# A change to a kernel

A Trainium2 kernel in raw Bass. Each change is traced through the code before it is run; then its result is given, and at the end why.

## The inputs

From the reference program:

~~~python
D_MODEL = 1024
BATCH = 1
SEQ = 256
DEPTH = 2
D_FF = 2816
FFN_RESIDUAL_SCALE = 0.5
EPS = 1e-6
BLOCK_Q = 128
A_WIDTH = 512
A_CONV = 3
B_WIDTH = 512
B_CONV = 31
C_HEADS = 4
C_QK_DIM = 64
C_V_DIM = 2 * C_QK_DIM
C_QK_WIDTH = C_HEADS * 2 * C_QK_DIM
C_V_WIDTH = C_HEADS * C_V_DIM
D_HEADS = 8
D_HEAD_DIM = 64
D_WIDTH = D_HEADS * D_HEAD_DIM
N_BRANCHES = 4
IN_SPLITS = (A_WIDTH, A_WIDTH, A_WIDTH,
             2 * B_WIDTH,
             C_QK_WIDTH, C_QK_WIDTH, C_V_WIDTH,
             D_WIDTH, D_WIDTH, D_WIDTH, D_HEADS,
             N_BRANCHES * D_MODEL)
IN_WIDTH = sum(IN_SPLITS)
GRID_W = 64
ROPE_THETA = 10000.0
HEAD_DIM = 64
BLOCK = 128
WINDOW = 128
A_HEADS = 6
A_KV_HEADS = 2
B_HEADS = 6
B_KV_HEADS = 2
C_NOPE = 64
C_ROPE = 32
C_V = 64
C_Q_RANK = 192
C_KV_RANK = 128
A_W = A_HEADS * HEAD_DIM
A_KV_W = A_KV_HEADS * HEAD_DIM
B_W = B_HEADS * HEAD_DIM
B_KV_W = B_KV_HEADS * HEAD_DIM
C_W = C_HEADS * C_V
MIX_W = A_W + B_W + C_W
IN_COLS = 2656
def setup_inputs(seed=0):
    out = dict(first_inputs(seed))
    for name, value in second_inputs(seed + 1).items():
        if name != "x":
            out[name + "_2"] = value
    return out
def setup_inputs(seed=0):
    import zlib
    import numpy as np
    out = dict(_drawn_inputs(seed))
    spreads = {}
    factors = {'b_conv_b': 2.764,
     'b_ln_b': 5.746,
     'c_lam_k2': 8.0,
     'norm_g_2': 8.0,
     'a_q_norm_2': 8.0,
     'a_k_norm_2': 8.0,
     'b_sink_2': 8.0,
     'c_q_norm_2': 8.0,
     'c_kv_norm_2': 8.0,
     'final_g_2': 2.676}
    for name, (base, spread) in spreads.items():
        noise = np.random.default_rng([zlib.crc32(name.encode()), seed]).standard_normal(out[name].shape)
        drawn = base * np.exp(spread * noise) if base else spread * noise
        out[name] = __import__('jax').numpy.asarray(drawn.astype(out[name].dtype))
    for name, factor in factors.items():
        out[name] = (out[name] * factor).astype(out[name].dtype)
    return out
~~~

## The kernel

This version passes the check below. Parts that the changes do not touch are left out, as marked.

~~~python
from contextlib import ExitStack
import numpy as np
import concourse.bass as bass
from concourse import mybir
ALU = mybir.AluOpType
ACT = mybir.ActivationFunctionType
AX = mybir.AxisListType.X
F32 = mybir.dt.float32
F32R = mybir.dt.float32r
BF16 = mybir.dt.bfloat16
P = 128
T = 256
NT = T // P
D = 1024
KD = D // P
FF = 2816
EPS = 1e-6
DEPTH = 2
HID = 512
KH = HID // P
CW = 2048
RING = 3
SLOTS = 5
AHEAD = 3
GF = T
NG = FF // GF
A_CONV = 3
B_CONV = 31
MASKED = -1e30
FFN_CH = 3 * NG
COLS_CH = 23
MERGE_CH = 24
WO_CH = 4
AT_FFN1 = 0
AT_COLS = AT_FFN1 + FFN_CH
AT_MERGE = AT_COLS + COLS_CH
AT_WO = AT_MERGE + MERGE_CH
AT_FFN2 = AT_WO + WO_CH
LAYER_CH = AT_FFN2 + FFN_CH
BLOCK1_CH = DEPTH * LAYER_CH
Z_AQ, Z_AK, Z_AV, Z_CQ, Z_CKV, Z_CKR, Z_BQ, Z_BK, Z_BV, Z_W = 0, 384, 512, 640, 832, 960, 992, 1376, 1504, 1632
Z_CHUNKS = [192, 192, 256, 192, 160, 192, 192, 256]
assert sum(Z_CHUNKS) == Z_W
Z_CH = len(Z_CHUNKS)
AT_UQ = Z_CH + 2
AT_UKV = AT_UQ + 1
GATES = (Z_CH, Z_CH + 1, AT_UKV + 1, AT_UKV + 2)
AT_WOUT = GATES[-1] + 1
LAYER2_CH = AT_WOUT + 4
STREAM_CH = BLOCK1_CH + DEPTH * LAYER2_CH
TOTAL_CH = STREAM_CH + RING
UQ_W, UKV_W, QR = 384, 512, 192
# ... lines 53 to 65 left out
CST = {}
# ... lines 67 to 70 left out
CST_W = _at
CST2 = CST["win"][0]
COLS = (14, 15, 0, 2, 1, 3, 22, 4, 5, 6, 7, 8, 9, 10, 11, 12, 13, 16, 17, 18, 19, 20, 21)
BRANCH = (0, 2, 3, 1)
V_PAIRS = (14, 20)
Z_PAIRS = {"lat": (3, 4), "aq": (0, 1), "kv": (2, 7), "bq": (5, 6)}
HCOLS = (("lat", 0), ("lat", 1), ("aq", 0), ("aq", 1), ("uq", 0), ("ukv", 0), ("kv", 0), ("kv", 1), ("bq", 0), ("bq", 1),
         ("gate", 3), ("gate", 0), ("gate", 1), ("gate", 2))
OUT_ORDER = (3, 0, 1, 2)
# ... lines 80 to 96 left out
LOAD = load_order()
def pair_at(g):
    return 0 if g == 0 else FFN_CH - 5 if g == NG - 1 else 3 * g - 1
# ... lines 100 to 118 left out
        for p, (name, half) in enumerate(HCOLS):
# ... lines 120 to 123 left out
WIDE = wide_chunks()
def wide_count(c):
    return sum(1 for x in WIDE if x <= c and WIDE[x][2] == 0)
def landed_counts():
    totals, counts = [0] * SLOTS, []
    for c in range(STREAM_CH):
        totals[c % SLOTS] += 32 if c in WIDE else 16
        counts.append(totals[c % SLOTS])
    return counts
LANDED = landed_counts()
GROUPS1 = 8
WARM = 18
COLS_V = (2, 3, 6, 7)
COLS_TAKEN = tuple(i for i in COLS if i not in COLS_V and i != 20)
def mix_steps():
    pe, act, dve = [], [], []
    def at(engine, slots, kind, numbers=None):
        for n, slot in zip(numbers or range(len(slots)), slots):
            engine.append((slot, kind, n))
    chunks = [("cols", i) for i in COLS]
    for b in range(4):
        for half in range(2):
            chunks += [("gate", (b, half, 0)), ("gate", (b, half, 1)), ("out", (b, half))]
    for slot, (kind, n) in enumerate(chunks):
        for half in range(2):
# ... lines 149 to 203 left out
MIX_PE, MIX_ACT, MIX_DVE = mix_steps()
COLS_A = tuple(i for i in COLS if i not in COLS_V)
HYB_V = tuple(i for name, i in HCOLS if name == "gate")
HYB_A = tuple((name, t) for name, i in HCOLS if name != "gate" and i == 0 for t in range(NT))
def chunk_width(c):
    if c in WIDE:
        return 4 * (WIDE[c][3] + WIDE[c][4])
    i = LOAD[c] - BLOCK1_CH
    if i < 0:
        return CW
    i %= LAYER2_CH
    if i < Z_CH:
        return KD * Z_CHUNKS[i]
    return {AT_UQ: 2 * UQ_W, AT_UKV: UKV_W}.get(i, CW)
FORGET_CH = tuple(l * LAYER_CH + AT_COLS + COLS.index(22) for l in range(DEPTH))
GROUPS2 = 8
TAKES = tuple((p, t) for p, (name, i) in enumerate(HCOLS) for t in range(NT) if name in ("uq", "ukv") or name in Z_PAIRS and i)
def hybrid_steps():
    pe, act, dve = [], [], []
    def at(engine, slots, kind, numbers=None):
        for n, slot in zip(numbers or range(len(slots)), slots):
            engine.append((slot, kind, n))
# ... lines 226 to 262 left out
HYB_PE, HYB_ACT, HYB_DVE = hybrid_steps()
def steps_before(steps, step, kind):
    return sum(1 for x in steps[:steps.index(step)] if x[0] == kind)
def program(nc, stream, x_in, pre_gain, post_gain, par1, par2, cst_in, out):
    ctx = ExitStack()
    with ctx:
        def sb(name, shape, dt=F32):
            return ctx.enter_context(nc.sbuf_tensor(name, shape, dt))
        def sem(name):
            return ctx.enter_context(nc.semaphore(name))
        whi = sb("whi", [P, SLOTS, CW], F32R)
        at = nc.sbuf_base
        sb("slots", [P, SLOTS, CW])
        raw = nc.alloc_sbuf_tensor_at("raw", [P, SLOTS, CW], F32, offset=at)
        wlo = nc.alloc_sbuf_tensor_at("wlo", [P, SLOTS, CW], F32R, offset=at)
        h = sb("h", [P, NT, D])
        xs = sb("xs", [P, 2, KD, T], F32R)
        xhi, xlo = xs[:, 0], xs[:, 1]
        mix = sb("mix", [P, 11456])
        at = nc.sbuf_base
        yar = sb("yar", [P, 6, KH * T], F32R)
        probT_b = nc.alloc_sbuf_tensor_at("probT_b", [P, 8, P], F32, offset=at)
        thb = sb("thb", [P, 1024])
        tmp = sb("tmp", [P, 1024])
        prob = sb("prob", [P, 4, T])
        probT = sb("probT", [P, 8, P])
        gpre = sb("gpre", [P, D])
        gpost = sb("gpost", [P, D])
        par = sb("par", [P, max(PAR1_W, PAR2_W)])
        p1, p2 = par[:, 0:PAR1_W], par[:, 0:PAR2_W]
        cst = sb("cst", [P, CST2])
        rq = sb("rq", [P, NT, 10])
        rs = sb("rs", [P, NT, 10])
        rtmp = sb("rtmp", [P, NT, 10])
        ropeg = sb("ropeg", [P, NT, 256])
        epst = sb("epst", [P, 8])
        halft = sb("halft", [P, 8])
        both = sb("both", [P, 8])
        small = sb("small", [P, 2, 32])
        bst = sb("bst", [P, NT, 8])
        lamb = sb("lamb", [P, 8])
        ps = ctx.enter_context(nc.psum_tensor("ps", [P, 8, 512], F32))
        def area(a, n):
            return mix[:, a:a + n]
# ... lines 307 to 312 left out
        PB = T + B_CONV - 1
        PA = T + A_CONV - 1
# ... lines 315 to 319 left out
        qk = area(5240, 4096).rearrange("p (w m t) -> p w m t", w=4, m=KH)
        xn = area(5240, 2048).rearrange("p (t n) -> p t n", t=NT)
        pad_a = area(9336 - KH * PA, KH * PA).rearrange("p (m t) -> p m t", m=KH)
        vtok = area(9336, 2048).rearrange("p (w t n) -> p w t n", w=2, t=NT)
# ... lines 324 to 331 left out
        def first_cut(part, half):
            return part[:, 0, :].rearrange("p (j k n) -> p j k n", j=2, k=4)[:, :, 2 * half:2 * half + 2, :]
        def yview(i):
            return yar[:, i, :].rearrange("p (m t) -> p m t", m=KH)
# ... lines 336 to 350 left out
        def cs(name):
            a, b = CST[name]
            return cst[:, a:b] if b <= CST2 else cst[:, a - CST2 + P:b - CST2 + P]
# ... lines 354 to 358 left out
        def pr1(name):
            a, b = PAR1[name]
            return p1[:, a:b]
        def pr2(name):
            a, b = PAR2[name]
            return p2[:, a:b]
        def acc(t):
            return ps[:, 4 + 2 * t:6 + 2 * t, :].rearrange("p a n -> p (a n)")
        score1 = ps[:, 4:6, :].rearrange("p m (i k) -> p i m k", i=2)
        def bank(b):
            return ps[:, b, :]
        def banks(b, n):
            return ps[:, b:b + n, :].rearrange("p a n -> p (a n)")
# ... lines 372 to 379 left out
        cst_in_s = sem("cst_in")
        ident_in = sem("ident_in")
        x_in_s = [sem(f"x_in{t}") for t in range(NT)]
        gpre_in = sem("gpre_in")
        gpost_in = sem("gpost_in")
        par_in = sem("par_in")
        setup = sem("setup")
        h_ready = sem("h_ready")
        sq_done = sem("sq_done")
        rq_ready = sem("rq_ready")
        rs_ready = sem("rs_ready")
        xn_ready = sem("xn_ready")
        acc_done = sem("acc_done")
        xt_done = sem("xt_done")
        xhi_done = sem("xhi_done")
        x_ready = sem("x_ready")
        gsum_done = sem("gsum_done")
        silu_done = sem("silu_done")
        prod_done = sem("prod_done")
# ... lines 399 to 453 left out
        cum = nc.dram_tensor("cum", (DEPTH, 8 * T), F32, kind="Internal").ap()
        block = ctx.enter_context(nc.Block())
        def gates_of(part, s):
            return part[:, s, :].rearrange("p (k n) -> p k n", k=KD)
        def layer1(l):
            return l * LAYER_CH
        def layer2(l):
            return BLOCK1_CH + l * LAYER2_CH
        def cols_taken(eng, l, i):
            if i in COLS_V:
                eng.wait_ge(evac_v, l * len(COLS_V) + COLS_V.index(i) + 1)
            else:
                eng.wait_ge(evac_a, l * len(COLS_A) + COLS_A.index(i) + 1)
        def hyb_taken(eng, l, name, i):
            if name == "gate":
                eng.wait_ge(evac_v, l * len(HYB_V) + (DEPTH * len(COLS_V) + HYB_V.index(i) + 1))
            else:
                eng.wait_ge(evac_a, l * len(HYB_A) + (DEPTH * len(COLS_A) + HYB_A.index((name, i)) + 1))
        def group1(g):
            w, hp = g // 4, g % 2
            return w, (g % 4 // 2 if w == 0 else 1 - g % 4 // 2), hp
        def group(g):
            if g < 2:
                return 2, g
            return (g - 2) // 3, (g - 2) % 3
        def item(q, e):
            return 64 * (e // 2), (2 if q == 2 else e % 2), (e % 2 if q == 2 else q)
        def flip2(j):
            return (2, 3, 0, 1)[j // 2], j % 2
        def hyb_free(eng, l, p, b):
            users = [x for x in range(p) if HCOLS[x][0] != "gate" or x % 2 == b]
            if users:
                name, i = HCOLS[users[-1]]
                hyb_taken(eng, l, name, i if name == "gate" else b)
        def score2(g):
            return ps[:, 4:6, :].rearrange("p a (e k) -> p (a e) k", e=2)
        def prob2(g):
            return (prob, gpost[:, :].rearrange("p (e k) -> p e k", e=4))[g % 2]
        def probT2(g):
            return (probT, probT_b)[g % 2]
        def acc_bank(X, t):
            return 4 * t if X >= 3 * DEPTH else 4 + 2 * t
        def turn_bank(X, t):
            return 6 - 4 * t if X > 3 * DEPTH else 4 + 2 * t
        def merged_bank(half, t):
            return (6, 0)[half] + t
        def hbuf(g):
            return 2 if g == NG - 1 else g % 2
        def products(f, g):
            return f * (NG + 1) + g + 2
        def acc_complete(eng, X, ch, t, n):
            if t and n:
                chunk_used(eng, ch)
            else:
                eng.wait_ge(acc_done, X * 3 + (2 * t + n + 1))
        def chunk_used(eng, ch):
            eng.wait_ge(used, ch + 1)
        @block.sync
        def _(sp):
            sp.dma_start(h[:, 0, :], x_in[0]).then_inc(x_in_s[0], 16)
            sp.dma_start(gpre[:, :], pre_gain[0].partition_broadcast(P)).then_inc(gpre_in, 16)
            sp.dma_start(h[:, 1, :], x_in[1]).then_inc(x_in_s[1], 16)
            for half in range(2):
# ... lines 517 to 534 left out
            for t in range(NT):
                for hf in range(2):
                    half = slice(hf * 512, (hf + 1) * 512)
                    sp.wait_ge(xn_ready, 16 * DEPTH + 2 * t + hf + 1)
                    sp.dma_start(out[t][:, half], xn[:, t, half]).then_inc(out_done, 16)
            sp.wait_ge(out_done, 16 * 2 * NT)
        @block.gpsimd
        def _(pool):
            pool.memset(epst[:, :], EPS)
            pool.memset(halft[:, :], -0.5)
            pool.drain()
            def rsqrt(i, n, w, t, add=True, at=0):
                pool.wait_ge(rq_ready, i * 2 + (n + 1))
                if add:
                    pool.tensor_tensor(rtmp[:, t, at:at + w], rq[:, t, at:at + w], epst[:, 0:w], ALU.add)
                    pool.drain()
                pool.tensor_tensor(rs[:, t, at:at + w], rtmp[:, t, at:at + w], halft[:, 0:w], ALU.pow).then_inc(rs_ready, 1)
            def pair(i, w, add=True, at=0):
                for t in range(NT):
                    rsqrt(i, t, w, t, add, at)
            def norms(i):
                for t in range(NT):
                    rsqrt(i + t, 0, 1, t, False)
                    rsqrt(i + t, 1, 1, t, False)
            pair(0, 1, False)
            for l in range(DEPTH):
                norms(l * 8 + 1)
                rsqrt(l * 8 + 3, 0, 4, 0)
                rsqrt(l * 8 + 3, 1, 4, 1)
                pair(l * 8 + 4, 1, False)
                norms(l * 8 + 5)
                norms(l * 8 + 7)
            for l in range(DEPTH):
                pair(l * 3 + (8 * DEPTH + 1), 2, True, 8)
                pair(l * 3 + (8 * DEPTH + 2), 8, False)
                pair(l * 3 + (8 * DEPTH + 3), 1, False)
        @block.scalar
        def _(act):
            A = act.activation
            def split(ch):
                if ch >= STREAM_CH:
                    return
                s = ch % SLOTS
                act.wait_ge(landed[s], LANDED[ch])
                if ch in FORGET_CH:
                    A(gates_of(whi, s)[:, :, 0:8], gates_of(raw, s)[:, :, 0:8], ACT.Copy).then_inc(hi_ready, 1)
                    return
                w = chunk_width(ch)
                A(whi[:, s, 0:w], raw[:, s, 0:w], ACT.Copy).then_inc(hi_ready, 1)
            def square(src, t, n, col):
                A(tmp[:, n * 512:(n + 1) * 512], src, ACT.Square, scale=1.0 / 32,
                  accum_out=rq[:, t, col + n:col + n + 1]).then_inc(sq_done, 1)
                act.drain()
            def squares_acc(X, ch, t, n):
                acc_complete(act, X, ch - 1, t, n)
                square(bank(acc_bank(X, t) + n), t, n, 0)
            def squares_h(X, t):
                for n in range(2):
                    act.wait_ge(h_ready, X * 4 + (2 * t + n + 1))
                    square(h[:, t, n * 512:(n + 1) * 512], t, n, 2)
            def turned(X, t):
                for hf in range(2):
                    act.wait_ge(xt_done, X * 4 + (2 * t + hf + 1))
                    A(xhi[:, 4 * hf:4 * hf + 4, t * P:(t + 1) * P],
                      bank(turn_bank(X, t) + hf).rearrange("p (k n) -> p k n", k=4), ACT.Copy).then_inc(xhi_done, 1)
            def gains(X):
                act.dma_start(gpre[:, :], pre_gain[X + 1].partition_broadcast(P)).then_inc(gpre_in, 16)
                if X < 3 * DEPTH:
                    act.dma_start(gpost[:, :], post_gain[X].partition_broadcast(P)).then_inc(gpost_in, 16)
            def boundary(X, ch, post, last=False):
                split(ch)
                if post:
                    split(ch + 1)
                    squares_acc(X, ch, 0, 0)
                    squares_acc(X, ch, 0, 1)
                squares_h(X, 0)
                if post:
                    squares_acc(X, ch, 1, 0)
                else:
                    split(ch + 1)
                if not last:
                    turned(X + 1, 0)
                if post:
                    squares_acc(X, ch, 1, 1)
                squares_h(X, 1)
                if not last:
                    split(ch + 2)
                    turned(X + 1, 1)
                    gains(X + 1)
            def ffn(ch, f):
                def silu_of(g):
                    act.wait_ge(gsum_done, f * (NG - 1) + g)
                    act.wait_ge(prod_done, products(f, g - 1))
                    A(silu, gate_sum, ACT.Silu).then_inc(silu_done, 1)
                def hidden(g):
                    act.wait_ge(prod_done, products(f, g))
                    A(hhi[hbuf(g)].rearrange("p m t -> p (m t)"), prod, ACT.Copy).then_inc(hhi_done, 1)
# ... lines 632 to 651 left out
            for t in range(NT):
                act.wait_ge(x_in_s[t], 16)
                for n in range(2):
                    square(h[:, t, n * 512:(n + 1) * 512], t, n, 2)
            for half in range(2):
                if half:
# ... lines 658 to 662 left out
            split(2)
            act.dma_start(gpost[:, :], post_gain[0].partition_broadcast(P)).then_inc(gpost_in, 16)
            act.dma_start(cst[:, P:CST2], cst_in[:, P:CST2]).then_inc(cst_in_s, 16)
            act.dma_start(gpre[:, :], pre_gain[1].partition_broadcast(P)).then_inc(gpre_in, 16)
            for l in range(DEPTH):
                ch = layer1(l)
                if l:
                    act.wait_ge(h_ready, (l * 3 - 1) * 4 + 1)
                act.dma_start(p1, par1[l]).then_inc(par_in, 16)
                ffn(ch + AT_FFN1, l * 2)
                boundary(l * 3, ch + AT_COLS, True)
                def merged_high(half):
                    for t in range(NT):
                        act.wait_ge(mt_done, l * 4 + (2 * half + t + 1))
                        A(mhi[:, half * 4:half * 4 + 4, t * P:(t + 1) * P],
                          bank(merged_bank(half, t)).rearrange("p (k n) -> p k n", k=4), ACT.Copy,
                          scale=0.5).then_inc(mh_done, 1)
                act.wait_ge(lam_prod, l + 1)
                A(lamb[:, 2:4], lamb[:, 0:2], ACT.Exp).then_inc(lam_exp, 1)
                for kind, n in MIX_ACT:
# ... lines 683 to 720 left out
                    elif kind == "gate":
# ... lines 722 to 724 left out
                        for t in range(NT):
                            if t == 0:
                                act.wait_ge(wide_done, wide_count(c))
                            else:
                                chunk_used(act, c)
                            A(thb[:, t * 512:(t + 1) * 512], bank(1 - t), ACT.Tanh, scale=0.5).then_inc(th_ready, 1)
                    elif kind == "m_turn":
                        merged_high(0)
# ... lines 733 to 777 left out
                    elif kind == "o_norm":
                        t = n
                        act.wait_ge(o_read, l * 8 + (2 * t + 2))
                        for e in range(4):
                            ins = A(tmp[:, e * P:(e + 1) * P], otok[:, t, e * P:(e + 1) * P], ACT.Square, scale=128.0 ** -0.5,
                                    accum_out=rq[:, t, e:e + 1])
                        ins.then_inc(rq_ready, 1)
                        act.drain()
                    elif kind == "flip":
# ... lines 787 to 798 left out
            for l in range(DEPTH):
                ch = layer2(l)
                X = l + 3 * DEPTH
                if l:
                    act.wait_ge(h_ready, (X - 1) * 4 + 1)
                    act.dma_start(p2, par2[l]).then_inc(par_in, 16)
                for step in HYB_ACT:
# ... lines 806 to 840 left out
                    elif kind == "l_square":
                        for t in range(NT):
# ... lines 843 to 845 left out
                            A(tmp[:, 704:832], z[:, t, Z_CKV:Z_CKR], ACT.Square, scale=128.0 ** -0.5,
                              accum_out=rq[:, t, 9:10]).then_inc(rq_ready, 1)
                            act.drain()
                    elif kind == "o_copy":
# ... lines 850 to 871 left out
                    elif kind == "exp":
# ... lines 873 to 881 left out
                        for e in range(ne):
                            ins = A(prob2(g)[:, e, :], src[:, e, :], ACT.Exp, bias=small[:, g % 2, e:e + 1],
                                    scale=0.125 if br < 2 else 96.0 ** -0.5, accum_out=small[:, g % 2, 4 + e:5 + e])
                        ins.then_inc(exp_done, 1)
                    elif kind == "copy":
# ... lines 887 to 893 left out
                    elif kind == "o_high":
# ... lines 895 to 897 left out
                        A(mhi[:, m0:m1, :], gT[:, m0:m1, :], ACT.Copy).then_inc(oh_done, 1)
                boundary(X, ch + LAYER2_CH, False, l == DEPTH - 1)
        @block.vector
        def _(dve):
            TT, TS, STT = dve.tensor_tensor, dve.tensor_scalar, dve.scalar_tensor_tensor
            def split(ch):
                if ch >= STREAM_CH:
                    return
                s = ch % SLOTS
                dve.wait_ge(hi_ready, ch + 1)
                if ch in FORGET_CH:
                    TT(gates_of(whi, s)[:, :, 8:16], gates_of(raw, s)[:, :, 0:8], gates_of(whi, s)[:, :, 0:8].bitcast(F32),
                       ALU.subtract).then_inc(lo_v, 1)
                    return
                w = chunk_width(ch)
                TT(wlo[:, s, 0:w], raw[:, s, 0:w], whi[:, s, 0:w].bitcast(F32), ALU.subtract).then_inc(lo_v, 1)
            def mean_square(n, t, col):
                dve.wait_ge(sq_done, n)
                STT(out=rtmp[:, t, 0:1], in0=rq[:, t, col:col + 1], scalar=EPS, in1=rq[:, t, col + 1:col + 2], op0=ALU.add,
                    op1=ALU.add).then_inc(rq_ready, 1)
            def normed(t, n):
                dve.wait_ge(rs_ready, n)
                for hf in range(2):
                    half = slice(hf * 512, (hf + 1) * 512)
                    STT(out=xn[:, t, half], in0=h[:, t, half], scalar=rs[:, t, 0:1], in1=gpre[:, half],
                        op0=ALU.mult, op1=ALU.mult).then_inc(xn_ready, 1)
            def low(X, t, hf):
                dve.wait_ge(xhi_done, X * 4 + (2 * t + hf + 1))
                sl = (slice(None), slice(4 * hf, 4 * hf + 4), slice(t * P, (t + 1) * P))
                TT(xlo[sl], bank(turn_bank(X, t) + hf).rearrange("p (k n) -> p k n", k=4), xhi[sl].bitcast(F32),
                   ALU.subtract).then_inc(x_ready, 1)
            def boundary(X, i, q, ch, share=None, last=False):
                split(ch)
                if share:
                    split(ch + 1)
                    dve.wait_ge(gpost_in, X * 16 + 16)
                dve.wait_ge(gpre_in, X * 16 + 32)
                for t in range(NT):
                    for n in range(2):
                        half = slice(n * 512, (n + 1) * 512)
                        if share:
                            if n:
                                mean_square(q + (4 * t + 2), t, 0)
                            else:
                                dve.wait_ge(sq_done, q + (4 * t + 1))
                            STT(out=thb[:, half], in0=bank(acc_bank(X, t) + n), scalar=share, in1=gpost[:, half], op0=ALU.mult,
                                op1=ALU.mult)
                        else:
                            acc_complete(dve, X, ch - 1, t, n)
                            TT(h[:, t, half], bank(acc_bank(X, t) + n), h[:, t, half], ALU.add).then_inc(h_ready, 1)
                        if t and not last and not (share and n):
                            low(X + 1, 0, n)
                    dve.drain()
                    if share:
                        dve.wait_ge(rs_ready, i * 2 + (2 * t + 1))
                        for n in range(2):
                            half = slice(n * 512, (n + 1) * 512)
                            STT(out=h[:, t, half], in0=thb[:, half], scalar=rs[:, t, 0:1], in1=h[:, t, half],
                                op0=ALU.mult, op1=ALU.add).then_inc(h_ready, 1)
                        if t:
                            low(X + 1, 0, 1)
                        mean_square(q + (4 * t + 4), t, 2)
                        normed(t, i * 2 + (2 * t + 2))
                    else:
                        mean_square(q + (2 * t + 2), t, 2)
                        normed(t, i * 2 + (t + 1))
                        if t == 0:
                            split(ch + 1)
                if not last:
                    low(X + 1, 1, 0)
                    low(X + 1, 1, 1)
                    split(ch + 2)
            def ffn(ch, f):
                def both_added(out, b):
                    return dve.tensor_reduce(out.rearrange("p (m t) -> p m t", m=2),
                                             ps[:, b:b + 2, :].rearrange("p m (a t) -> p m t a", a=2), AX, ALU.add)
                def sum_gate(g, c):
                    chunk_used(dve, c)
                    dve.wait_ge(silu_done, products(f, g - 1))
                    both_added(gate_sum, 0).then_inc(gsum_done, 1)
                def up(g, c):
                    chunk_used(dve, c + 1)
                    both_added(up_sum, 2)
                    dve.drain()
                    dve.wait_ge(silu_done, products(f, g))
                    TT(prod, silu, up_sum, ALU.mult).then_inc(prod_done, 1)
                    dve.drain()
                def hidden(g, src):
                    dve.wait_ge(hhi_done, f * NG + g + 1)
                    TT(hlo[hbuf(g)].rearrange("p m t -> p (m t)"), src,
                       hhi[hbuf(g)].rearrange("p m t -> p (m t)").bitcast(F32), ALU.subtract).then_inc(h2_ready, 1)
                    dve.drain()
# ... lines 990 to 1001 left out
                    split(c + 4)
                    up(g, c)
                    if g < NG - 1:
                        split(c + 5)
                    hidden(g, prod)
            dve.memset(small[:, :, :], 0.0)
            dve.drain()
            dve.sem_inc(setup, 1)
            for t in range(NT):
                mean_square(2 * t + 2, t, 2)
                if t == 0:
                    dve.wait_ge(gpre_in, 16)
                dve.wait_ge(x_in_s[t], 16)
                normed(t, t + 1)
            for half in range(2):
                dve.wait_ge((hi_half, hi_ready)[half], 1)
                TT(first_cut(wlo, half), first_cut(raw, half), first_cut(whi, half).bitcast(F32),
                   ALU.subtract).then_inc((lo_half, lo_v)[half], 1)
            for t in range(NT):
                low(0, t, 0)
                low(0, t, 1)
            split(1)
            split(2)
            dve.wait_ge(ident_in, 16)
            TT(both[0:16, :], ident[0:16, 0:8], ident[0:16, 8:16], ALU.add).then_inc(both_ready, 1)
            for l in range(DEPTH):
# ... lines 1028 to 1038 left out
                dve.wait_ge(lam_exp, l + 1)
                STT(out=lamb[:, 4:5], in0=lamb[:, 3:4], scalar=-1.0, in1=lamb[:, 2:3], op0=ALU.mult, op1=ALU.add)
                dve.drain()
                STT(out=lamb[:, 5:6], in0=lamb[:, 4:5], scalar=-1.0, in1=pr1("lam_init"), op0=ALU.mult,
                    op1=ALU.subtract)
                def merged_low(half):
                    for t in range(NT):
                        dve.wait_ge(mh_done, l * 4 + (2 * half + t + 1))
                        cut = (slice(None), slice(half * 4, half * 4 + 4), slice(t * P, (t + 1) * P))
                        STT(out=mlo[cut], in0=bank(merged_bank(half, t)).rearrange("p (k n) -> p k n", k=4), scalar=0.5,
                            in1=mhi[cut].bitcast(F32), op0=ALU.mult, op1=ALU.subtract).then_inc(m_ready, 1)
                dve.memset(pad_a[:, :, 0:A_CONV - 1], 0.0)
                dve.memset(pad_b[:, :, 0:B_CONV - 1], 0.0)
                dve.drain()
                for kind, n in MIX_DVE:
# ... lines 1054 to 1122 left out
                    elif kind == "ln_stats":
                        for t in range(NT):
# ... lines 1125 to 1128 left out
                            dve.drain()
                            TS(rtmp[:, t, 0:1], bst[:, t, 7:8], EPS, None, ALU.add).then_inc(rq_ready, 1)
                    elif kind == "ln_apply":
                        for t in range(NT):
                            dve.wait_ge(rs_ready, l * 16 + (8 + t + 1))
                            TS(lnt[:, t, :], bank(4 + t), bst[:, t, 6:7], rs[:, t, 0:1], ALU.subtract,
                               ALU.mult).then_inc(lnx_ready, 1)
# ... lines 1136 to 1146 left out
                    elif kind == "f_turn":
# ... lines 1148 to 1152 left out
                        STT(out=fbuf[:, 16:32], in0=fbuf[:, 0:16], scalar=-1.0, in1=fbuf[:, 0:16], op0=ALU.mult,
                            op1=ALU.max).then_inc(f_abs, 1)
                    elif kind == "f_tok":
                        dve.wait_ge(f_log, l + 1)
# ... lines 1157 to 1230 left out
                    elif kind == "o_scale":
                        t = n
                        o4 = otok[:, t, :].rearrange("p (e d) -> p e d", e=4)
                        dve.wait_ge(rs_ready, l * 16 + (6 + t + 1))
                        TT(o4, o4, rs[:, t, 0:4].unsqueeze(2).to_broadcast([P, 4, P]), ALU.mult)
                        dve.drain()
# ... lines 1237 to 1250 left out
            for l in range(DEPTH):
                ch = layer2(l)
                X = l + 3 * DEPTH
                R = 16 * DEPTH
# ... lines 1255 to 1257 left out
                    def cut(v):
                        return v.rearrange("p h (s c n) -> p h s c n", s=sub, c=2)
# ... lines 1260 to 1268 left out
                def rotate(x, heads, tab, sub, n):
                    w = heads * sub * 2 * n
                    turn_pair(x, thb[:, 0:w].rearrange("p (h d) -> p h d", h=heads),
                              tmp[:, 0:w].rearrange("p (h d) -> p h d", h=heads), heads, tab, sub, n)
                    dve.drain()
                dve.wait_ge(cst_in_s, 32)
                for step in HYB_DVE:
# ... lines 1276 to 1298 left out
                    elif kind == "a_mean":
                        for t, b in enumerate((tmp, thb)):
                            dve.wait_ge(a_sq, l * 2 + (t + 1))
                            dve.tensor_reduce(rq[:, t, 0:8], b[:, 512:1024].rearrange("p (e d) -> p e d", e=8), AX, ALU.add)
                            dve.drain()
                            TS(rtmp[:, t, 0:8], rq[:, t, 0:8], EPS, None, ALU.add).then_inc(rq_ready, 1)
                    elif kind == "a_rotate":
                        for t in (n,):
# ... lines 1307 to 1314 left out
                            dve.drain()
                            dve.wait_ge(rs_ready, l * 6 + (R + 4 + t + 1))
                            TT(x, thb[:, 0:512].rearrange("p (e d) -> p e d", e=8),
                               rs[:, t, 0:8].unsqueeze(2).to_broadcast([P, 8, 64]), ALU.mult).then_inc(qk_tok, 1)
                            dve.drain()
                    elif kind == "l_norm":
                        dve.wait_ge(par_in, l * 16 + (16 * DEPTH + 16))
                        for t in range(NT):
                            zq, zk = z[:, t, Z_CQ:Z_CKV], z[:, t, Z_CKV:Z_CKR]
                            dve.wait_ge(rs_ready, l * 6 + (R + 2 + t + 1))
                            STT(out=zq, in0=zq, scalar=rs[:, t, 8:9], in1=pr2("c_qn"), op0=ALU.mult, op1=ALU.mult)
                            STT(out=zk, in0=zk, scalar=rs[:, t, 9:10], in1=pr2("c_kvn"), op0=ALU.mult,
# ... lines 1327 to 1333 left out
                    elif kind == "b_rotate":
                        for t in (n,):
                            hyb_taken(dve, l, "bq", t)
                            rotate(z[:, t, Z_BQ:Z_BV].rearrange("p (h d) -> p h d", h=8), 8, (rope[:, t, 128:192], rope[:, t, 192:256]), 1, 32)
                            TT(z[:, t, Z_BQ:Z_BV], thb[:, 0:512], tmp[:, 0:512], ALU.add).then_inc(qk_tok, 1)
                            dve.drain()
                    elif kind == "cq_rotate":
# ... lines 1341 to 1355 left out
                    elif kind == "max":
# ... lines 1357 to 1362 left out
                        G = 8 * DEPTH + g + 1
# ... lines 1364 to 1374 left out
                            def four(a):
                                return sm[:, a:a + 4].rearrange("p (v e) -> p v e", v=2)
# ... lines 1377 to 1418 left out
        def _(pe):
            def ready(ch):
                pe.wait_ge(lo_v, ch + 1)
            def mm3(dst, lh, ll, rh, rl, first, last):
                pe.matmul(dst, lh, rh, start=first, stop=False)
                pe.matmul(dst, lh, rl, start=False, stop=False)
                return pe.matmul(dst, ll, rh, start=False, stop=last)
            def wts(part, s, k):
                return part[:, s, :].rearrange("p (k n) -> p k n", k=k)
            def features(ch, b, halves=(0, 1), ks=range(KD)):
                s = ch % SLOTS
                wh, wl = wts(whi, s, KD), wts(wlo, s, KD)
                for m in halves:
                    for k in ks:
                        ins = mm3(ps[:, b, m * T:(m + 1) * T], wh[:, k, m * P:(m + 1) * P], wl[:, k, m * P:(m + 1) * P],
                                  xhi[:, k, :], xlo[:, k, :], k == 0, k == KD - 1)
                if 1 in halves and KD - 1 in ks:
                    ins.then_inc(used, 1)
            def both_parts(ch, b, m):
                s = ch % SLOTS
                wh, wl = wts(whi, s, KD), wts(wlo, s, KD)
                for k in range(KD):
                    pe.matmul(bank(b).rearrange("p (a t) -> p a t", a=2), wh[:, k, m * P:(m + 1) * P], xs[:, :, k, :],
                              start=(k == 0), stop=False)
                for k in range(KD):
                    ins = pe.matmul(bank(b)[:, 0:T], wl[:, k, m * P:(m + 1) * P], xhi[:, k, :], start=False,
                                    stop=(k == KD - 1))
                if m:
                    ins.then_inc(used, 1)
            def tokens(ch, b, w, halves=(0, 1)):
                s = ch % SLOTS
                for t in halves:
                    for k in range(KD):
                        o = k * w
                        ins = mm3(ps[:, b, t * w:(t + 1) * w], xhi[:, k, t * P:(t + 1) * P], xlo[:, k, t * P:(t + 1) * P],
                                  whi[:, s, o:o + w], wlo[:, s, o:o + w], k == 0, k == KD - 1)
                if 1 in halves:
                    ins.then_inc(used, 1)
            def wide_k(part, c, k):
                na, nb = WIDE[c][3:]
                w = part[:, c % SLOTS, 0:4 * (na + nb)]
                if na == nb:
                    return w.rearrange("p (j k n) -> p k j n", j=2, k=4)[:, k]
                return w.rearrange("p (k n) -> p k n", k=4)[:, k]
            def wide_bank(b, c):
                na, nb = WIDE[c][3:]
                if na == nb:
                    return bank(b)[:, 0:2 * na].rearrange("p (j n) -> p j n", j=2)
                return bank(b)[:, 0:na + nb]
            def wide_tokens(c, b, t, ks=range(4)):
                half = WIDE[c][2]
                for k in ks:
                    kk = 4 * half + k
                    ins = mm3(wide_bank(b, c), xhi[:, kk, t * P:(t + 1) * P], xlo[:, kk, t * P:(t + 1) * P],
                              wide_k(whi, c, k), wide_k(wlo, c, k), kk == 0, kk == KD - 1)
                if 3 not in ks:
                    return
                if t:
                    ins.then_inc(used, 1)
                elif half:
                    ins.then_inc(wide_done, 1)
# ... lines 1480 to 1502 left out
            def rows(ch, lh, ll, first):
                s = ch % SLOTS
                wh, wl = wts(whi, s, 2), wts(wlo, s, 2)
                for k in range(2):
                    for t in range(NT):
                        for n in range(2):
                            ins = mm3(ps[:, 4 + 2 * t + n, :], lh[:, k, t * P:(t + 1) * P], ll[:, k, t * P:(t + 1) * P],
                                      wh[:, k, n * 512:(n + 1) * 512], wl[:, k, n * 512:(n + 1) * 512],
                                      first and k == 0, False)
                ins.then_inc(used, 1)
            def turns(X, t):
                for k in range(KD):
                    if k % 4 == 0:
                        pe.wait_ge(xn_ready, X * 4 + (2 * t + k // 4 + 1))
                    ins = pe.transpose(bank(turn_bank(X, t) + k // 4)[:, k % 4 * P:(k % 4 + 1) * P],
                                       xn[:, t, k * P:(k + 1) * P], ident)
                    if k % 4 == 3:
                        ins.then_inc(xt_done, 1)
            def rows_of(X, ch, lh, ll, t, final, first, last=False, parts=(0, 1)):
                s = ch % SLOTS
                wh, wl = wts(whi, s, 2), wts(wlo, s, 2)
# ... lines 1524 to 1535 left out
            def rows_tail(X, chs, lhs, lls, wait):
                for t in range(NT):
                    for j, (ch, lh, ll) in enumerate(zip(chs, lhs, lls)):
                        if t == 0:
                            ready(ch)
                            wait(j)
                        rows_of(X, ch, lh, ll, t, ch is chs[-1], False)
            def first_part(c, t, part, x, waits=(), ks=range(4)):
                for w in waits:
                    pe.wait_ge(*w)
                for k in ks:
                    kk = 4 * c + k
                    ins = pe.matmul(wide_bank(t, c), x[:, kk, t * P:(t + 1) * P], wide_k(part, c, k),
                                    start=(part is whi and x is xhi and kk == 0), stop=(x is xlo and kk == KD - 1))
                return ins
# ... lines 1551 to 1565 left out
                def turn_hidden():
                    for t in range(NT):
                        for m in range(2):
                            ins = pe.transpose(bank(3)[:, m * T + t * P:m * T + (t + 1) * P],
                                               prod[:, t * GF + m * P:t * GF + (m + 1) * P], ident)
                    ins.then_inc(ht_done, 1)
# ... lines 1572 to 1603 left out
                def tail_wait(j):
                    pe.wait_ge(h2_ready, f * NG + (NG - 2 + j))
# ... lines 1606 to 1618 left out
                def turn_merged(half):
                    for t in range(NT):
                        for k in range(4):
                            ins = pe.transpose(bank(merged_bank(half, t))[:, k * P:(k + 1) * P],
                                               merged[:, t, half * 512 + k * P:half * 512 + (k + 1) * P], ident)
                        ins.then_inc(mt_done, 1)
# ... lines 1625 to 1784 left out
            for l in range(DEPTH):
                ch = layer2(l)
                X = l + 3 * DEPTH
# ... lines 1788 to 1928 left out
    def put(name, a):
        c[:, CST[name][0]:CST[name][1]] = a.reshape(P, -1)
# ... lines 1931 to 1938 left out
    def tables(pos, dim):
        inv = np.float32(10000.0) ** (-np.arange(0, dim, 2, dtype=np.float32) / np.float32(dim))
        ang = pos.astype(np.float32)[:, None] * inv[None, :]
        ang = np.concatenate([ang, ang], axis=-1)
        sign = np.concatenate([-np.ones(dim // 2), np.ones(dim // 2)]).astype(np.float32)
        return np.cos(ang), np.sin(ang) * sign
# ... lines 1945 to 1952 left out
def pack(w):
    kt = w.shape[0] // P
    a = w.reshape(kt, P, w.shape[1]).transpose(1, 0, 2).reshape(P, -1)
    out = np.zeros((P, CW), np.float32)
    out[:, :a.shape[1]] = a
    return out
# ... lines 1959 to 1962 left out
        def cut(w, k):
            chunks.append(pack(w[:, k * GF:(k + 1) * GF]))
        def down(k):
            chunks.append(pack(d[k * GF:(k + 1) * GF, :]))
# ... lines 1967 to 2016 left out
def kernel(**inputs):
# ... lines 2018 to 2041 left out
    post = np.stack([i[n][l] for l in range(DEPTH) for n in ("ffn1_post_g", "mix_post_g", "ffn2_post_g")])
# ... lines 2043 to 2045 left out
    args = [nc.dram_tensor(k, v.shape, mybir.dt.from_np(v.dtype), kind="ExternalInput").ap() for k, v in arrays.items()]
    args.append(nc.dram_tensor("out", (NT, P, D), F32, kind="ExternalOutput").ap())
# ... lines 2048 to 2051 left out
~~~

## The check

Each version is built for the chip and then run in the instruction-level simulator with its race detector on. The run must end, and the outputs must be finite and agree with the reference within bounds. A version can fail by a data race, a semaphore race, a deadlock, NaN or inf, wrong values, a read of memory that it has not written, or a refusal by the build. The simulator fills memory that was never written with NaN and refuses most reads of bytes that still belong to an earlier tile.

## Change 1, to the kernel above

~~~diff
--- before.py
+++ after.py
@@ -291,9 +291,10 @@
         par = sb("par", [P, max(PAR1_W, PAR2_W)])
         p1, p2 = par[:, 0:PAR1_W], par[:, 0:PAR2_W]
         cst = sb("cst", [P, CST2])
-        rq = sb("rq", [P, NT, 10])
+        rq = sb("rq", [P, NT, 12])
         rs = sb("rs", [P, NT, 10])
         rtmp = sb("rtmp", [P, NT, 10])
+        hsq = sb("hsq", [P, NT, 8])
         ropeg = sb("ropeg", [P, NT, 256])
         epst = sb("epst", [P, 8])
         halft = sb("halft", [P, 8])
@@ -386,6 +387,7 @@
         setup = sem("setup")
         h_ready = sem("h_ready")
         sq_done = sem("sq_done")
+        z_ready = sem("z_ready")
         rq_ready = sem("rq_ready")
         rs_ready = sem("rs_ready")
         xn_ready = sem("xn_ready")
@@ -552,11 +554,15 @@
             def pair(i, w, add=True, at=0):
                 for t in range(NT):
                     rsqrt(i, t, w, t, add, at)
+            def row_norm(i, n, t):
+                pool.wait_ge(rq_ready, i * 2 + (n + 1))
+                pool.tensor_tensor(rs[:, t, 1:2], hsq[:, t, 0:1], halft[:, 0:1], ALU.pow).then_inc(rs_ready, 1)
             def norms(i):
                 for t in range(NT):
                     rsqrt(i + t, 0, 1, t, False)
-                    rsqrt(i + t, 1, 1, t, False)
-            pair(0, 1, False)
+                    row_norm(i + t, 1, t)
+            for t in range(NT):
+                row_norm(0, t, t)
             for l in range(DEPTH):
                 norms(l * 8 + 1)
                 rsqrt(l * 8 + 3, 0, 4, 0)
@@ -588,6 +594,9 @@
             def squares_acc(X, ch, t, n):
                 acc_complete(act, X, ch - 1, t, n)
                 square(bank(acc_bank(X, t) + n), t, n, 0)
+            def squares_z(X, t, n):
+                act.wait_ge(z_ready, X * 4 + (2 * t + n + 1))
+                square(thb[:, n * 512:(n + 1) * 512], t, n, 4)
             def squares_h(X, t):
                 for n in range(2):
                     act.wait_ge(h_ready, X * 4 + (2 * t + n + 1))
@@ -605,18 +614,21 @@
                 split(ch)
                 if post:
                     split(ch + 1)
-                    squares_acc(X, ch, 0, 0)
-                    squares_acc(X, ch, 0, 1)
-                squares_h(X, 0)
-                if post:
+                    for n in range(2):
+                        squares_acc(X, ch, 0, n)
+                        squares_z(X, 0, n)
                     squares_acc(X, ch, 1, 0)
                 else:
+                    squares_h(X, 0)
                     split(ch + 1)
                 if not last:
                     turned(X + 1, 0)
                 if post:
+                    squares_z(X, 1, 0)
                     squares_acc(X, ch, 1, 1)
-                squares_h(X, 1)
+                    squares_z(X, 1, 1)
+                else:
+                    squares_h(X, 1)
                 if not last:
                     split(ch + 2)
                     turned(X + 1, 1)
@@ -915,12 +927,39 @@
                 dve.wait_ge(sq_done, n)
                 STT(out=rtmp[:, t, 0:1], in0=rq[:, t, col:col + 1], scalar=EPS, in1=rq[:, t, col + 1:col + 2], op0=ALU.add,
                     op1=ALU.add).then_inc(rq_ready, 1)
-            def normed(t, n):
+            def normed_half(t, hf, col):
+                half = slice(hf * 512, (hf + 1) * 512)
+                STT(out=xn[:, t, half], in0=h[:, t, half], scalar=rs[:, t, col:col + 1], in1=gpre[:, half],
+                    op0=ALU.mult, op1=ALU.mult).then_inc(xn_ready, 1)
+            def normed(t, n, col):
                 dve.wait_ge(rs_ready, n)
                 for hf in range(2):
-                    half = slice(hf * 512, (hf + 1) * 512)
-                    STT(out=xn[:, t, half], in0=h[:, t, half], scalar=rs[:, t, 0:1], in1=gpre[:, half],
-                        op0=ALU.mult, op1=ALU.mult).then_inc(xn_ready, 1)
+                    normed_half(t, hf, col)
+            def weighted(X, ch, t, n, share):
+                half = slice(n * 512, (n + 1) * 512)
+                acc_complete(dve, X, ch - 1, t, n)
+                STT(out=thb[:, half], in0=bank(acc_bank(X, t) + n), scalar=share, in1=gpost[:, half], op0=ALU.mult,
+                    op1=ALU.mult).then_inc(z_ready, 1)
+                dve.drain()
+            def cross(t, n):
+                half = slice(n * 512, (n + 1) * 512)
+                STT(out=prob[:, 2 * n:2 * n + 2, :].rearrange("p e k -> p (e k)"), in0=thb[:, half], scalar=2.0 / D,
+                    in1=h[:, t, half], op0=ALU.mult, op1=ALU.mult, accum_out=rq[:, t, 6 + n:7 + n])
+                dve.drain()
+            def added(t, n):
+                half = slice(n * 512, (n + 1) * 512)
+                STT(out=h[:, t, half], in0=thb[:, half], scalar=rs[:, t, 0:1], in1=h[:, t, half],
+                    op0=ALU.mult, op1=ALU.add).then_inc(h_ready, 1)
+            def grown(n, t):
+                s, g = rs[:, t, 0:1], hsq[:, t, 0:1]
+                dve.wait_ge(sq_done, n)
+                for k in range(2):
+                    STT(out=hsq[:, t, 1 + k:2 + k], in0=rq[:, t, 4 + k:5 + k], scalar=s, in1=rq[:, t, 6 + k:7 + k], op0=ALU.mult,
+                        op1=ALU.add)
+                dve.drain()
+                STT(out=hsq[:, t, 3:4], in0=hsq[:, t, 1:2], scalar=hsq[:, t, 2:3], in1=s, op0=ALU.add, op1=ALU.mult)
+                dve.drain()
+                STT(out=g, in0=hsq[:, t, 3:4], scalar=g, in1=epst[:, 0:1], op0=ALU.add, op1=ALU.max).then_inc(rq_ready, 1)
             def low(X, t, hf):
                 dve.wait_ge(xhi_done, X * 4 + (2 * t + hf + 1))
                 sl = (slice(None), slice(4 * hf, 4 * hf + 4), slice(t * P, (t + 1) * P))
@@ -933,36 +972,37 @@
                     dve.wait_ge(gpost_in, X * 16 + 16)
                 dve.wait_ge(gpre_in, X * 16 + 32)
                 for t in range(NT):
+                    if share:
+                        weighted(X, ch, t, 0, share)
+                        if t:
+                            low(X + 1, 0, 0)
+                        cross(t, 0)
+                        weighted(X, ch, t, 1, share)
+                        mean_square(q + (4 * t + 3), t, 0)
+                        cross(t, 1)
+                        dve.wait_ge(rs_ready, i * 2 + (2 * t + 1))
+                        grown(q + (4 * t + 4), t)
+                        added(t, 0)
+                        dve.drain()
+                        dve.wait_ge(rs_ready, i * 2 + (2 * t + 2))
+                        normed_half(t, 0, 1)
+                        added(t, 1)
+                        dve.drain()
+                        normed_half(t, 1, 1)
+                        if t:
+                            low(X + 1, 0, 1)
+                        continue
                     for n in range(2):
                         half = slice(n * 512, (n + 1) * 512)
-                        if share:
-                            if n:
-                                mean_square(q + (4 * t + 2), t, 0)
-                            else:
-                                dve.wait_ge(sq_done, q + (4 * t + 1))
-                            STT(out=thb[:, half], in0=bank(acc_bank(X, t) + n), scalar=share, in1=gpost[:, half], op0=ALU.mult,
-                                op1=ALU.mult)
-                        else:
-                            acc_complete(dve, X, ch - 1, t, n)
-                            TT(h[:, t, half], bank(acc_bank(X, t) + n), h[:, t, half], ALU.add).then_inc(h_ready, 1)
-                        if t and not last and not (share and n):
+                        acc_complete(dve, X, ch - 1, t, n)
+                        TT(h[:, t, half], bank(acc_bank(X, t) + n), h[:, t, half], ALU.add).then_inc(h_ready, 1)
+                        if t and not last:
                             low(X + 1, 0, n)
                     dve.drain()
-                    if share:
-                        dve.wait_ge(rs_ready, i * 2 + (2 * t + 1))
-                        for n in range(2):
-                            half = slice(n * 512, (n + 1) * 512)
-                            STT(out=h[:, t, half], in0=thb[:, half], scalar=rs[:, t, 0:1], in1=h[:, t, half],
-                                op0=ALU.mult, op1=ALU.add).then_inc(h_ready, 1)
-                        if t:
-                            low(X + 1, 0, 1)
-                        mean_square(q + (4 * t + 4), t, 2)
-                        normed(t, i * 2 + (2 * t + 2))
-                    else:
-                        mean_square(q + (2 * t + 2), t, 2)
-                        normed(t, i * 2 + (t + 1))
-                        if t == 0:
-                            split(ch + 1)
+                    mean_square(q + (2 * t + 2), t, 2)
+                    normed(t, i * 2 + (t + 1), 0)
+                    if t == 0:
+                        split(ch + 1)
                 if not last:
                     low(X + 1, 1, 0)
                     low(X + 1, 1, 1)
@@ -1008,11 +1048,13 @@
             dve.drain()
             dve.sem_inc(setup, 1)
             for t in range(NT):
-                mean_square(2 * t + 2, t, 2)
+                dve.wait_ge(sq_done, 2 * t + 2)
+                STT(out=hsq[:, t, 0:1], in0=rq[:, t, 2:3], scalar=EPS, in1=rq[:, t, 3:4], op0=ALU.add,
+                    op1=ALU.add).then_inc(rq_ready, 1)
                 if t == 0:
                     dve.wait_ge(gpre_in, 16)
                 dve.wait_ge(x_in_s[t], 16)
-                normed(t, t + 1)
+                normed(t, t + 1, 1)
             for half in range(2):
                 dve.wait_ge((hi_half, hi_ready)[half], 1)
                 TT(first_cut(wlo, half), first_cut(raw, half), first_cut(whi, half).bitcast(F32),
~~~

### Trace

1. The hunks, in order.
- `rq` grows to 12 columns; new SBUF tensor `hsq` [P, NT, 8].
- New semaphore `z_ready`.
- GpSimd: `row_norm` writes `rs[:, t, 1:2]` from `hsq[:, t, 0:1]`; it replaces the second `rsqrt` of `norms` and the opening `pair(0, 1, False)`.
- ScalarE: `squares_z` waits `z_ready`, squares a half of `thb` into `rq` columns 4, 5.
- ScalarE `boundary`, post case: `squares_h` removed, order becomes acc, z, acc, z per tile.
- VectorE: new `normed_half`, `weighted` (reads PSUM `acc_bank(X, t) + n`, writes `thb`, increments `z_ready`), `cross` (writes `prob`, `rq` columns 6, 7), `added`, `grown` (`hsq`, `epst`).
- VectorE `boundary`, share case rewritten; the wait `dve.wait_ge(sq_done, q + (4 * t + 1))` is removed.
- Opening: `hsq[:, t, 0:1]` written instead of `rtmp`; `normed` reads column 1.

2. `sq_done` counts. Before, a post boundary ran per tile acc0, acc1, h0, h1, so q+4t+1..4. Now the order is acc(t,0)=q+4t+1, z(t,0)=q+4t+2, acc(t,1)=q+4t+3, z(t,1)=q+4t+4. `mean_square(q + (4 * t + 3), t, 0)` needs acc(t,1): count 3 matches. `grown(q + (4 * t + 4), t)` needs z(t,1): count 4 matches. The total stays 8 per boundary, so `q` of later boundaries holds.

3. `z_ready` counts. `weighted` increments four times per share boundary; share boundaries are X = 0..5 and come first. `squares_z` waits X*4 + 2t + n + 1: X=0 gives 1..4, X=3 gives 13..16, X=5 gives 21..24. Each value is met by the matching `weighted`.

4. Can the engines wait on each other for ever? X=0, t=0: VectorE `weighted(0,0)` needs only `acc_done` ≥ 1; ScalarE acc(0,0), z(0,0) after it; `weighted(0,1)` needs `acc_done` ≥ 2; ScalarE reaches count 4; `grown` posts `rq_ready`; GpSimd posts `rs_ready`. For t=1: ScalarE acc(1,0), then `turned(X + 1, 0)` needs `xt_done`, which needs `xn_ready` of tile 0, already posted. VectorE `weighted(1,0)`, then `low(X + 1, 0, 0)` waits `xhi_done`, which `turned` posts without needing later VectorE work. No cycle shows.

5. PSUM reads of the accumulator. For X=0, `acc_bank(0, 0)` = 4, so (t,n) = (0,0) is bank 4, (0,1) bank 5, (1,0) bank 6, (1,1) bank 7. ScalarE: `acc_complete(act, X, ch - 1, t, n)` then `square(bank(acc_bank(X, t) + n), t, n, 0)`. VectorE: `acc_complete(dve, X, ch - 1, t, n)` then `STT(out=thb[:, half], in0=bank(acc_bank(X, t) + n), ...)`. For (0,0) both wait on `acc_done` ≥ 0*3 + 1 = 1. Both operands cover all 128 partitions of bank 4.

6. Does any line order these two reads? In the passing code VectorE read the bank only after `dve.wait_ge(sq_done, q + (4 * t + 1))` for n=0 and after `mean_square(q + (4 * t + 2), t, 0)` for n=1, so ScalarE's read had completed. The waits before `weighted(X, ch, 0, 0)` now are `hi_ready` (from `split`, posted by ScalarE before its squares), `gpost_in`, `gpre_in` and `acc_done`. None follows acc(0,0). ScalarE, for its part, waits on `z_ready` only in `squares_z(X, 0, 0)`, after its read of bank 4. The Trainium skill, page "PSUM — Partial Sum Buffer", states that two engines on one bank × quadrant at once raise `PSUM_COLLISION`, a ScalarE read with a VectorE read included, and that the readers mostly get wrong data. The two reads of bank 4 are unordered and are released by the same increment.

7. The other three banks. `weighted(0,1)` reads bank 5 after `cross(0,0)` and `acc_done` ≥ 2; ScalarE's acc(0,1) is count q+3, and `mean_square(q + 3)` stands after `weighted`, not before. Unordered again. Bank 6 at t=1: the last count VectorE waited on is q+4, ScalarE's read is q+5. Bank 7: `low(X + 1, 0, 0)` orders VectorE after `turned`, but acc(1,1) comes later on ScalarE, and ScalarE has seen `z_ready` only for (1,0). Unordered. At X=5 the same holds with `acc_done` ≥ 16.

8. TensorE overwriting banks 4, 5. `turn_bank(X + 1, 0)` = 4 for X+1 ≤ 6. `turns` waits `xn_ready`, posted after `grown` waited q+4, so ScalarE's reads of banks 4 and 5 are complete; `dve.drain()` in `weighted` completes VectorE's. This closes.

9. `thb` reuse. `weighted(1,0)` overwrites `thb[:, 0:512]`, read by z(0,0) (count q+2) and `added(0,0)`. `grown` waited q+4, and `dve.drain()` follows each `added`. Closed. At t=1 the last ScalarE read, q+8, is waited in `grown`.

10. `h` and `rq`. `cross(t, n)` reads `h` before `added` writes it, with a drain between. `rq` columns 6, 7 are written by `cross` with a drain before `grown`; columns 4, 5 follow `sq_done`. `accum_out` is new on a `scalar_tensor_tensor`; whether the builder accepts it on this instruction is not printed, and the Trainium skill does not say. `prob[:, 2n:2n+2, :]` is 2×256 = 512 columns, matching the half. Earlier readers of `prob` in the mixer lie in lines left out.

11. `hsq`, `rs`, `epst`. `hsq[:, t, 0:1]` is first written in the opening, read by `row_norm(0, t, t)` after `rq_ready` ≥ t+1. `grown` reads column 0 after that, since `normed` waited `rs_ready`. Columns 1, 2, 3 are written before their reads with drains between. `epst` is set by GpSimd and drained before its first `rs_ready`, which VectorE has waited on. `norms(1)`, t=0: `rsqrt(1, 0)` waits `rq_ready` ≥ 3, `row_norm(1, 1, 0)` waits ≥ 4; VectorE posts 3 in `mean_square`, 4 in `grown`, and waits `rs_ready` 3 and 4 with i=1. The counts agree. All inputs start at partition 0.

12. Values. With h' = h + s·z, mean(h'²) = mean(h²) + s·(s·mean(z²) + 2·mean(z·h)). `square` gives sum/1024 per half, `cross` gives 2/D times the sum, and `grown` forms s·Σ(s·rq4,5 + rq6,7) + g, with EPS carried in g from the opening. The algebra is right; the mixer changes `h` only through these boundaries in the printed lines. The hybrid boundaries use column 0 as before.

13. Weighing. Counts, deadlock, initial writes and algebra close. The unordered ScalarE and VectorE reads of bank 4 at X=0, t=0, n=0 exist on every schedule and are met at the first boundary, then banks 5 to 7. A refusal of `accum_out` is possible but rests on nothing printed. The forecast is a data race in the form of a PSUM bank conflict.

Verdict before the run: it fails with a data race (chance of passing: 14 in 100).

### Result

The version failed with a data race.

~~~text
PsumBankConflict: PSUM bank conflict (core 0): DVE READ(ps) and the earlier Activation READ(ps) both use PSUM bank 4, partitions 0-31, and nothing orders them: the earlier instruction is Activation instruction #73 and engine DVE is only synchronized with Activation instructions through #72.
Prior Instruction I-935 : ACT Activation wait:S[acc_done]>=1 out=[dt.float32@tmp_set:[[1024, 128], [1, 512]], dt.float32@rq_set:[[24, 128], [1, 1]]] in=[dt.float32@ps_set+2048:[[4096, 128], [1, 512]], 0, 0.03125, 0] func=ActivationFunctionType.Square  update:S[sq_done]++1
Current Instruction I-2746 : DVE TensorScalarPtr wait:S[acc_done]>=1 out=[dt.float32@thb_set:[[1024, 128], [1, 512]]] in=[dt.float32@ps_set+2048:[[4096, 128], [1, 512]], 0.5, dt.float32@gpost_set:[[1024, 128], [1, 512]]] op0=AluOpType.mult reverse0=False op1=AluOpType.mult reverse1=False apply_transpose=False is_tensor_scalar_addr=False is_scalar_tensor_tensor=True is_tensor_tensor_scan=False negate_second_output=False  update:S[z_ready]++1
~~~

## Trying a fix

Steps 5 to 7 found this: DVE I-2746, `weighted` at X=0, reads bank 4 on `acc_done` ≥ 1 alone, synchronized with Activation only through #72, while square #73 (I-935) reads it. Each `weighted` needs its own count: q+4t+1 for n=0, q+4t+3 for n=1.

~~~diff
--- before.py
+++ after.py
@@ -936,7 +936,7 @@
                 for hf in range(2):
                     normed_half(t, hf, col)
-            def weighted(X, ch, t, n, share):
+            def weighted(X, q, t, n, share):
                 half = slice(n * 512, (n + 1) * 512)
-                acc_complete(dve, X, ch - 1, t, n)
+                dve.wait_ge(sq_done, q + (4 * t + 2 * n + 1))
                 STT(out=thb[:, half], in0=bank(acc_bank(X, t) + n), scalar=share, in1=gpost[:, half], op0=ALU.mult,
                     op1=ALU.mult).then_inc(z_ready, 1)
@@ -974,9 +974,9 @@
                 for t in range(NT):
                     if share:
-                        weighted(X, ch, t, 0, share)
+                        weighted(X, q, t, 0, share)
                         if t:
                             low(X + 1, 0, 0)
                         cross(t, 0)
-                        weighted(X, ch, t, 1, share)
+                        weighted(X, q, t, 1, share)
                         mean_square(q + (4 * t + 3), t, 0)
                         cross(t, 1)
~~~

Each `weighted` now follows the completed ScalarE square of its bank, which itself followed `acc_complete`. No cycle appears: count q+3 needs only z(0,0), whose `z_ready` the first `weighted` posts; q+7 needs z(1,0) and `turned`, fed by tile 0. The waits also order `thb` and `prob` behind earlier ScalarE work. The remaining risks are the result of `accum_out` in `cross` and aliases in lines left out. Chance of passing: 80 in 100.

The patched version passed the check.

The run confirms that the `sq_done` waits order the reads of banks 4 to 7 and that no wait cycle arises; no chip ran the patched version. It is a cure: each `weighted` waits for the square of its own bank, and the square's own `acc_complete` covers the accumulation. VectorE's read no longer overlaps that square, and the wait in `mean_square(q + (4 * t + 3), t, 0)` now repeats one already met.

## Why change 1 failed

The rule is in the Trainium skill, page "PSUM — Partial Sum Buffer": two engines on one bank × quadrant at once collide, read against read included. Before the change, `dve.wait_ge(sq_done, q + (4 * t + 1))` protected VectorE's read for n=0 and `mean_square(q + (4 * t + 2), t, 0)` the one for n=1. A chip would likely be harmed: by that page a collision ends with status 1004 and colliding readers mostly get wrong data (not run).

The trace in hindsight. Steps 5 and 6 decided it. The failing run stopped at bank 4, so it did not show step 7's conflicts on banks 5 to 7; the patched version orders them with counts q+3, q+5 and q+7. The doubt of step 10 about the builder is settled: the version built with `accum_out` on `scalar_tensor_tensor`. The patched version leaves `cross` and `grown` unchanged and passes, which supports steps 11 and 12 in the simulator only. Steps 2, 7 and 11 took `q` and `i` from call sites left out, and the counts of the patch rest on the same `q`; step 10 left the mixer's readers of `prob` unchecked.

To carry over. When a change removes or replaces a wait in front of an access to a PSUM bank, list the other engines that read or write that bank in the same quadrant and check that the remaining waits still order each pair. On trn2 two engines that read one bank × quadrant at the same time collide even though neither writes.
